# A change to a kernel

A Trainium2 kernel in raw Bass. Each change is traced through the code before it is run; then its result is given, and at the end why.

## The inputs

From the reference program:

~~~python
D_MODEL = 1024
BATCH = 1
SEQ = 1024
DEPTH = 1
DEC_BATCH = 1
DEC_SEQ = 64
PAST_LEN = 512
CHUNK = 64
HEAD_DIM = 64
A_HEADS = 8
A_KV = 2
IDX_HEADS = 4
IDX_DIM = 64
TOPK_MAX = 256
Q_BLOCK = 128
B_HEADS = 8
B_KV = 2
WINDOW = 128
W_CHUNKS = WINDOW // CHUNK
A_WIDTH = A_HEADS * HEAD_DIM
B_WIDTH = B_HEADS * HEAD_DIM
N_BUCKETS = 32
MAX_DISTANCE = 1024
EPS = 1e-6
NEG = -1e30
COL_NAMES = ('a_q', 'a_k', 'a_v', 'a_z', 'i_q', 'i_k', 'i_w', 'b_q', 'b_k', 'b_v', 'b_z', 'g_a', 'g_b')
COL_SIZES = (A_WIDTH, A_KV * HEAD_DIM, A_KV * HEAD_DIM, A_WIDTH, IDX_HEADS * IDX_DIM, IDX_DIM, IDX_HEADS,
             B_WIDTH, B_KV * HEAD_DIM, B_KV * HEAD_DIM, B_WIDTH, D_MODEL, D_MODEL)
IN_WIDTH = sum(COL_SIZES)
kernel_name = 'hybrid_dsa_swa_stream_step'
_drawn_inputs = setup_inputs
def setup_inputs(seed: int = 0) -> dict:
    key = jax.random.key(seed)
    ks = jax.random.split(key, 22)
    f32 = jnp.float32
    def nrm(k, shape, s=1.0):
        return s * jax.random.normal(k, shape, f32)
    wc = min(WINDOW, PAST_LEN)
    return {
        'x_prompt': nrm(ks[0], (BATCH, SEQ, D_MODEL)),
        'x_sample': nrm(ks[1], (DEC_BATCH, DEC_SEQ, D_MODEL)),
        'cache_a_k': nrm(ks[2], (DEPTH, DEC_BATCH, PAST_LEN, A_KV, HEAD_DIM)),
        'cache_a_v': nrm(ks[3], (DEPTH, DEC_BATCH, PAST_LEN, A_KV, HEAD_DIM)),
        'cache_a_ik': nrm(ks[4], (DEPTH, DEC_BATCH, PAST_LEN, IDX_DIM)),
        'cache_b_k': nrm(ks[5], (DEPTH, DEC_BATCH, wc, B_KV, HEAD_DIM)),
        'cache_b_v': nrm(ks[6], (DEPTH, DEC_BATCH, wc, B_KV, HEAD_DIM)),
        'c_prompt': nrm(ks[7], (BATCH, D_MODEL)),
        'c_sample': nrm(ks[8], (DEC_BATCH, D_MODEL)),
        'norm_g': 1.0 + nrm(ks[9], (DEPTH, D_MODEL), 0.05),
        'w_ada': nrm(ks[10], (DEPTH, D_MODEL, 3 * D_MODEL), 0.5 * D_MODEL ** -0.5),
        'b_ada': nrm(ks[11], (DEPTH, 3 * D_MODEL), 0.01),
        'w_in': nrm(ks[12], (DEPTH, D_MODEL, IN_WIDTH), D_MODEL ** -0.5),
        'a_q_norm': 1.0 + nrm(ks[13], (DEPTH, HEAD_DIM), 0.05),
        'a_k_norm': 1.0 + nrm(ks[14], (DEPTH, HEAD_DIM), 0.05),
        'b_q_norm': 1.0 + nrm(ks[15], (DEPTH, HEAD_DIM), 0.05),
        'b_k_norm': 1.0 + nrm(ks[16], (DEPTH, HEAD_DIM), 0.05),
        'b_sinks': nrm(ks[17], (DEPTH, B_HEADS)),
        'rel_bias': nrm(ks[18], (N_BUCKETS, A_HEADS + B_HEADS), 0.5),
        'w_oa': nrm(ks[19], (DEPTH, A_WIDTH, D_MODEL), A_WIDTH ** -0.5),
        'w_ob': nrm(ks[20], (DEPTH, B_WIDTH, D_MODEL), B_WIDTH ** -0.5),
        'w_out': nrm(ks[21], (DEPTH, D_MODEL, D_MODEL), D_MODEL ** -0.5),
    }
def setup_inputs(seed=0):
    import zlib
    import numpy as np
    out = dict(_drawn_inputs(seed))
    spreads = {}
    factors = {'cache_a_k': 5.068,
     'cache_a_v': 3.998,
     'cache_a_ik': 4.492,
     'b_ada': 4.099,
     'a_q_norm': 8.0,
     'b_q_norm': 43.38,
     'b_sinks': 64.0,
     'rel_bias': 6.302}
    for name, (base, spread) in spreads.items():
        noise = np.random.default_rng([zlib.crc32(name.encode()), seed]).standard_normal(out[name].shape)
        drawn = base * np.exp(spread * noise) if base else spread * noise
        out[name] = jnp.asarray(drawn.astype(out[name].dtype))
    for name, factor in factors.items():
        out[name] = (out[name] * factor).astype(out[name].dtype)
    return out
~~~

## The kernel

This version passes the check below. Parts that the changes do not touch are left out, as marked.

~~~python
import concourse.bass as bass
from concourse import mybir
from contextlib import ExitStack
F32 = mybir.dt.float32
F32R = mybir.dt.float32r
BF16 = mybir.dt.bfloat16
I32 = mybir.dt.int32
ALU = mybir.AluOpType
ACT = mybir.ActivationFunctionType
AX = mybir.AxisListType
D = 1024
KD = D // 128
SEQ, DEC, PAST, WIN = 1024, 64, 512, 128
TOK = SEQ + DEC
NT = SEQ // 128 + 1
SAMPLE = NT - 1
HD = 64
CHUNK = 64
# ... lines 19 to 22 left out
NEG_BIG = 1e30
# ... lines 24 to 34 left out
def build_program(nc, t):
    ctx = ExitStack()
    with ctx:
        def at(name, shape, dt, offset):
            return nc.alloc_sbuf_tensor_at(name, shape, dt, offset=SBUF0 + offset)
        def sem(name):
            return ctx.enter_context(nc.semaphore(name))
# ... lines 42 to 46 left out
        WB = 69632
# ... lines 48 to 50 left out
        XB = WB + 65536 + 8192
        XT = at("XT", [128, KD, TOK], F32, XB)
        IQT = at("IQT", [128, 4, TOK], F32R, XB)
        IKT = at("IKT", [128, 2, SEQ], F32R, XB + 17408)
        IKTS = at("IKTS", [128, 2, PAST + DEC], F32R, XB + 25600)
        STG2 = at("STG2", [128, 2, CW], F32, XB + 30208)
        STG = at("STG", [128, 3, CW], F32, XB)
        ZS = at("ZS", [128, 2, 384], F32, XB + 6144)
        ZC = at("ZC", [128, 2, 384], F32, XB + 9216)
        TD = at("TD", [DEC, 2, 4, 128], F32, XB + 6144)
        TD1 = at("TD1", [128, KD, CW], F32, WB + 16384)
        HS = at("HS", [128, KD, 128], F32R, XB + 20352)
        MASK = at("MASK", [128, 5184], BF16, XB + 24448)
        SCB = XB + 34816
# ... lines 65 to 76 left out
        WGATE = [at(f"WGATE{i}", [128, D], F32, XB + 12288 + 4096 * i) for i in range(2)]
        GSB = at("GSB", [128, D // 4], F32, XB + 20480)
# ... lines 79 to 87 left out
        IDF = small("IDF", [128, 128])
# ... lines 89 to 91 left out
        SINK = small("SINK", [128, 8])
# ... lines 93 to 101 left out
        SCL = small("SCL", [128, KD, 2])
        SS = small("SS", [128, NT])
        RV = at("RV", [128, NT], F32, WB + 32768 + 14336)
        RI = at("RI", [128, NT], I32, WB + 32768 + 14336 + 64)
        RT = at("RT", [128, NT], F32, WB + 32768 + 14336 + 128)
        RY = small("RY", [128, NT])
        IW = small("IW", [128, NT, 4])
        M8 = small("M8", [128, 2, 8])
        NM = small("NM", [128, 2, 8])
        DEN = small("DEN", [128, 2, 8])
        ES = small("ES", [128, 2, 8])
        SD = small("SD", [128, 8])
        RDEN = small("RDEN", [128, 2, 8])
        IN2 = [at(f"IN{i}", [128, 6, 2, HD], F32R, off[0] + 3072 * i) for i in range(2)]
        NIDX = at("NIDX", [128, 2, IDX_W], F32, off[0] + 6144)
        CIK = at("CIK", [128, 4, HD], F32, off[0] + 6144 + 2624)
        SSQ = at("SSQ", [128, NT * 20], F32, off[0] + 9792)
        RVQ = at("RVQ", [128, NT * 20], F32, off[0])
        RIQ = at("RIQ", [128, NT * 20], I32, off[0] + 768)
        RTQ = at("RTQ", [128, NT * 20], F32, off[0] + 1536)
        RYQ = at("RYQ", [128, NT * 20], F32, XB + 23552)
        assert SBUF0 + off[0] + 9792 + 720 <= 229344, off[0]
        BTA = at("BTA", [128, 8, 1024], F32, 0)
        BTB = at("BTB", [128, 8, 256], F32, 32768)
        KTAS = at("KTAS", [128, 2, PAST + DEC], F32R, 57344)
        QKV = at("QKV", [128, NAT_W], F32, WB)
        KT = at("KT", [128, 2, 2, SEQ], F32R, WB + 8192)
        QT = [at("QT0", [128, 2, 8, 128], F32R, WB + 24576), at("QT1", [128, 2, 8, 128], F32R, WB + 65536)]
# ... lines 130 to 138 stand in the diff
        VA = at("VA", [128, 8, 128], F32, 121856)
        VAS = at("VAS", [128, 5, 128], F32, 125952)
        VB = at("VB", [128, 8, 128], F32, 128512)
        VBS = at("VBS", [128, 2, 128], F32, 132608)
        XX = [at("XX0", [128, 20, HD], F32, XB + 8192), at("XX1", [128, 20, HD], F32, XB + 13312)]
        PB = [at(f"PB{i}", [128, 1024], F32, o) for i, o in enumerate((XB, XB + 4096, SCB, SCB + 4096, off[0] + 4096))]
        NPB = len(PB)
        RB = at("RB", [128, 4, 128], F32, 67584)
        ATX = at("ATX", [128, 4, DEC], F32, SCB + 16384)
        RDX = at("RDX", [128, 4, 128], F32, 67584)
        RDT = at("RDT", [8, 2, 128], F32, 133632)
        PT = [at("PT0", [128, 1024], F32, SCB + 8192), at("PT1", [128, 1024], F32, SCB + 12288),
              at("PT2", [128, 1024], F32, XB + 18432)]
        ATS = at("ATS", [128, 2, 4, 128], F32, off[0])
        CK = at("CK", [128, 5, 128], F32, off[0] + 8192)
        ZH = at("ZH", [128, KD, TOK], F32R, 0)
        ZL = at("ZL", [128, KD, TOK], F32R, 34816)
        MH = at("MH", [128, KD, TOK], F32R, 69632)
        ML = at("ML", [128, KD, TOK], F32R, 104448)
        ZST = [at(f"ZST{g}", [128, KD, GROUPS[g][1]], F32, (102400, WB, WB + 12288)[g]) for g in range(3)]
        WOH = [at("WOH0", [128, KD, 128], F32R, 135168), at("WOH1", [128, KD, 128], F32R, XB)]
        WOL = [at("WOL0", [128, KD, 128], F32R, 139264), at("WOL1", [128, KD, 128], F32R, XB + 4096)]
        ORAW = at("ORAW", [128, 2, KD, 128], F32, XB + 8192)
        GT = at("GT", [128, 3, 2, 384], F32, XB + 16384)
        TM = at("TM", [128, 2, 3, 384], F32, XB + 25600)
        MLP = (2, 3, 4, 5, 6, 0, 1, 7)
        GATE = at("GATE", [128, 2, D], F32, SCB)
        YW = 256
# ... lines 167 to 172 left out
        URAW = [at(f"URAW{i}", [128, KD, YW], F32, XB + 8192 * i) for i in range(2)]
# ... lines 174 to 186 left out
        btad = nc.dram_tensor("btad", [128, 8, 1024], F32).ap()
        btbd = nc.dram_tensor("btbd", [128, 8, 256], F32).ap()
# ... lines 189 to 214 left out
        gated_out = sem("gated_out")
        mrow_ready = sem("mrow_ready")
        mod_pe = sem("mod_pe")
        mod_ready = sem("mod_ready")
        bvd_out = sem("bvd_out")
        bias_out = sem("bias_out")
        h_ready = sem("h_ready")
        scl_ready = sem("scl_ready")
        hh_done = sem("hh_done")
        hl_done = sem("hl_done")
        hi_done = sem("hi_done")
        hs_ready = sem("hs_ready")
        lo_done = sem("lo_done")
        idx_pe = sem("idx_pe")
        idx_evac = sem("idx_evac")
        idx_hi = sem("idx_hi")
        idx_lo = sem("idx_lo")
        idx_t = sem("idx_t")
        idx_tev = sem("idx_tev")
        ik_out = [sem(f"ik_out{i}") for i in range(2)]
        score_pe = sem("score_pe")
        relu_done = sem("relu_done")
        acc_done = sem("acc_done")
        sel_step = sem("sel_step")
        mask_done = sem("mask_done")
        piece_pe = sem("piece_pe")
        piece_ev = sem("piece_ev")
        nat_copied = sem("nat_copied")
# ... lines 243 to 248 stand in the diff
        rest_in = sem("rest_in")
        bta_in = sem("bta_in")
        btp_in = [sem(f"btp_in{i}") for i in range(2)]
        zt_in = [sem(f"zt_in{i}") for i in range(2)]
        qkv_in = sem("qkv_in")
        rms_ready = sem("rms_ready")
        xg_ready = sem("xg_ready")
        xn4_ready = sem("xn4_ready")
        split_hi = sem("split_hi")
        k_out = sem("k_out")
        copy_out = sem("copy_out")
        qk_pe = sem("qk_pe")
        min_done = sem("min_done")
        exp_done = sem("exp_done")
        tr_pe = sem("tr_pe")
        tev_dve = sem("tev_dve")
        tev_act = sem("tev_act")
        pv_pe = sem("pv_pe")
        sink_sum = sem("sink_sum")
        sink_act = sem("sink_act")
        rden_done = sem("rden_done")
        rdd_out = [sem(f"rdd_out{i}") for i in range(2)]
        rb_in = sem("rb_in")
        zr_done = sem("zr_done")
        att_done = sem("att_done")
        att_out = [sem(f"att_out{i}") for i in range(2)]
        z_in = [sem(f"z_in{i}") for i in range(3)]
        uq_in = [sem(f"uq_in{i}") for i in range(2)]
# ... lines 277 to 297 left out
        for tt in range(2, NT):
# ... lines 299 to 302 left out
        for tt in range(NT):
# ... lines 304 to 310 left out
        def tcols(tt):
            return slice(128 * tt, 128 * tt + rows_of(tt))
        CHUNKS = [("idx", 0, IDX_W)]
# ... lines 314 to 316 left out
        NCH = len(CHUNKS)
        PIECES = []
        for c in range(1, NCH):
# ... lines 320 to 324 left out
        PEND = [len([1 for c, _, _ in PIECES if c <= e]) for e in range(NCH)]
# ... lines 326 to 347 left out
        UNITS = [(tt, br, h) for tt in range(NT) for br in range(2) for h in (SPAIRS if tt == SAMPLE else HEADS)]
# ... lines 349 to 351 left out
        AZ = [(0, 0), (0, 1), (1, 0), (1, 1), (2, 0), (2, 1)]
# ... lines 353 to 355 left out
        def unit_keys(u):
            tt, br, _ = UNITS[u]
            return keys_b(tt) if br else keys_of(tt)
# ... lines 359 to 385 left out
        for tt in range(NT):
# ... lines 387 to 432 left out
        def split_parts(x):
# ... lines 434 to 442 left out
            if tt == SAMPLE:
                return [(dst[:, 0, c:c + r], dst[:, 1, c:c + r], src[:, br, 0:r])
                        for br, (dst, c) in enumerate(((KTAS, PAST), (KTBS, WIN)))]
            return [(KT[:, :, 0, tcols(tt)], KT[:, :, 1, tcols(tt)], src[:, 0:2, :])]
        def split_high(act, x):
            act.wait_ge(tr_pe, TIDX[x] + 1)
            if x == ("Q", 1, 0):
                act.wait_ge(lo_done, KD * NCH)
# ... lines 451 to 462 left out
        def t_evac(eng, copy, x, done):
# ... lines 464 to 485 left out
            elif x[0] == "R" and x[1] in RGX:
# ... lines 487 to 493 left out
                last = nc.vector.tensor_tensor(dst, bank(4 + q % 3)[:, 0:4 * r].rearrange("p (b n) -> p b n", b=4), ats(g), ALU.mult)
# ... lines 495 to 500 left out
        def rsqrt_chain(link, out, ss, v, i, tmp, scale):
            link(nc.vector.tensor_scalar(v, ss, scale, EPS, ALU.mult, ALU.add))
            link(nc.vector.tensor_scalar(i, v.bitcast(I32), 1, None, ALU.arith_shift_right))
            link(nc.vector.tensor_scalar(i, i, -1.0, float(0x5F3759DF), ALU.mult, ALU.add))
            for step in range(3):
                y = out if step else i.bitcast(F32)
                link(nc.vector.tensor_tensor(tmp, y, y, ALU.mult))
                link(nc.vector.tensor_tensor(tmp, tmp, v, ALU.mult))
                link(nc.vector.tensor_scalar(tmp, tmp, -0.5, 1.5, ALU.mult, ALU.add))
                link(nc.vector.tensor_tensor(out, y, tmp, ALU.mult))
        def token_scale(eng, k, a, b):
            for m0, m1, j in ((a, min(b, SEQ), 0), (SEQ, b, 1)):
                if m0 < m1:
                    x = XT[:, k, m0:m1]
                    if eng is nc.vector:
                        last = nc.vector.tensor_scalar(x, x, SCL[:, k, j:j + 1], MOD[:, k, j:j + 1], ALU.mult, ALU.add)
# ... lines 517 to 523 left out
        def _(sp):
            def raw_load(n):
                c, k = n // KD, n % KD
                if c >= NCH:
# ... lines 528 to 553 left out
            for dst, src in ((IDF[:], t["ident"]), (NG[:], t["ng_cols"]), (BADA[:], t["bada_cols"])):
# ... lines 555 to 557 left out
            for k in range(KD):
                wada_load(0, k)
                if k == 2:
                    for dst, src in ((RELB[:], t["rel_bias"]), (ONEH[:], t["onehot"]), (GAM[:], t["gammas"]), (SINK[:], t["sinks"])):
# ... lines 562 to 591 left out
            for p, (c, j, w) in enumerate(PIECES):
# ... lines 593 to 603 left out
                    sp.dma_start(snat[tcols(w[1]), CW * (c - 1):CW * c], STG[0:r, q % 3, :]).then_inc(stg_out[q % 3], 16)
                else:
                    b = 4 * (c - 4) + w[1]
                    g0, gn = GROUPS[w[2]]
                    sp.dma_start(gz[128 * b:128 * (b + 1), g0:g0 + gn], STG[:, q % 3, 0:gn]).then_inc(stg_out[q % 3], 16)
                if j < KD:
                    raw_load(KD * (c + 1) + j + 4)
                if c == 3 and j in (7, 8):
                    wgate_load(j - 7)
                if p in GATE_AT:
                    wgate_load(GATE_AT[p] + 2)
                if p == ZP[GK]:
                    sp.wait_ge(gate_sb, 1)
                    for b in range(4):
                        sp.dma_start(gated[:, 256 * b:256 * (b + 1)], GSB[32 * b:32 * b + 2, :]).then_inc(gated_out, 16)
                if c == NCH - 1 and j == 0:
                    sp.wait_ge(piece_pe, PEND[NCH - 2])
                    for i in range(3):
                        sp.wait_ge(stg_out[i], 16 * ((PEND[3] - NT) // 3))
                    for i in range(2):
                        sp.wait_ge(stg2_out[i], 16 * ((NT + 1 - i) // 2))
                    sp.dma_start(QKV[:], snat[tcols(0), :]).then_inc(qkv_in, 16)
                    for dst, src in ((t["pa_v"], snat[0:SEQ, 640:768]), (t["sa_v"], snat[SEQ:TOK, 640:768]),
                                     (t["pb_v"], snat[SEQ - WIN:SEQ, 1408:1536]),
                                     (t["sb_v"][0:WIN - DEC, :], t["cache_bv"][DEC:WIN, :]),
                                     (t["sb_v"][WIN - DEC:WIN, :], snat[SEQ:TOK, 1408:1536]),
                                     (t["sb_k"][0:WIN - DEC, :], t["cache_bk"][DEC:WIN, :])):
                        sp.dma_start(dst, src).then_inc(copy_out, 16)
# ... lines 632 to 639 stand in the diff
                    sp.dma_start(VA0[:], snat[0:128, 640:768]).then_inc(kva_in, 16)
                if c == NCH - 1 and j == 8:
                    sp.wait_ge(xn4_ready, 1)
                    sp.dma_start(t["pa_k"][tcols(0), :], XX[0][:, 8:10, :]).then_inc(k_out, 16)
            sp.wait_ge(piece_pe, NP)
            vp = snat[0:SEQ, :].rearrange("(n p) c -> p n c", p=128)
            sp.dma_start(BTB[:], btbd).then_inc(kvb_in, 16)
            sp.dma_start(VB[:], vp[:, :, 1408:1536]).then_inc(kvb_in, 16)
            sp.dma_start(BTA[:, :, 768:1024], btad[:, :, 768:1024]).then_inc(kvc_in, 16)
            sp.dma_start(VA[:], vp[:, :, 640:768]).then_inc(kvc_in, 16)
            for dst, src in ((CK[:, 0:4, :], t["cache_ak"].rearrange("(n p) c -> p n c", p=128)), (CK[:, 4, :], t["cache_bk"]),
                             (VAS[:, 0:4, :], t["cache_av"].rearrange("(n p) c -> p n c", p=128)),
                             (VAS[0:DEC, 4, :], snat[SEQ:TOK, 640:768]),
                             (VBS[:, 0, :], t["cache_bv"]), (VBS[0:DEC, 1, :], snat[SEQ:TOK, 1408:1536])):
                sp.dma_start(dst, src).then_inc(rest_in, 16)
            for i in range(3):
                sp.wait_ge(stg_out[i], 16 * NST[i])
            wo_v = t["w_o"].rearrange("(k p) n -> p k n", p=128)
            att_v = attd.rearrange("(k p) n -> p k n", p=128)
            wout_v = t["w_out"].rearrange("(k p) n -> p k n", p=128)
            def o_load(j):
                if j >= KD:
                    return
                if j >= 2:
                    sp.wait_ge(ow_lo, j - 1)
                sp.dma_start(ORAW[:, j % 2, :, :], wo_v[:, :, 128 * j:128 * (j + 1)]).then_inc(oraw_in[j % 2], 16)
            def g_load(i):
                j, g = OPROJ[i]
                g0, gn = GROUPS[g]
                for b in range(2):
                    sp.dma_start(GT[:, (i + 2) % 3, b, 0:gn], gz[D * (1 + b) + 128 * j:D * (1 + b) + 128 * (j + 1), g0:g0 + gn]).then_inc(g_in[i % 3], 16)
            for s in range(S0, S1):
                if s == NU + 1:
                    sp.wait_ge(exp_done, NU)
                    g_load(0)
                if s in BT_AT:
                    tt = BT_AT[s]
                    if tt >= 3:
                        sp.wait_ge(min_done, 16 * (tt - 1) + 1)
                    sp.dma_start(BTA[:, :, 896 - 128 * tt:1024 - 128 * tt], btad[:, :, 896 - 128 * tt:1024 - 128 * tt]).then_inc(bta_in, 16)
                tt = prep(s, LOAD_AT)
                if tt is not None and tt >= 2:
                    sp.wait_ge(xg_ready, tt)
                    sp.dma_start(QKV[0:rows_of(tt), :], snat[tcols(tt), :]).then_inc(qkv_in, 16)
                if s in ZT_AT:
                    g = ZT_AT[s]
                    r = rows_of(g // 2)
                    if g == 2 * SAMPLE + 1:
                        sp.wait_ge(min_done, 8)
                    elif g >= 2:
                        sp.wait_ge(att_out[g % 2], 16 * (g // 2))
                    sp.dma_start(ats(g), gz[512 * (g % 2):512 * (g % 2) + 512, tcols(g // 2)].rearrange("(b p) n -> p b n", p=128)).then_inc(zt_in[g % 2], 16)
                if s in RB_AT:
                    g = RB_AT[s]
                    n = nh(g // 2)
                    wait_evac(sp, TIDX[("R", g, 0)])
                    sp.dma_start(rdd[g, 0:n, :], RDT[0:n, g % 2, :]).then_inc(rdd_out[g % 2], 16)
                if s - 1 in RB_AT:
                    g = RB_AT[s - 1]
                    r = rows_of(g // 2)
                    sp.wait_ge(rdd_out[g % 2], 16 * (g // 2 + 1))
                    if g >= 1:
                        sp.wait_ge(zr_done, g)
                    for kv in range(2):
                        sp.dma_start(RB[HD * kv:HD * (kv + 1), :, 0:r],
# ... lines 705 to 716 left out
                if s in OUT_AT:
                    g = OUT_AT[s]
                    tt, br = g // 2, g % 2
# ... lines 720 to 723 left out
                    sp.dma_start(attd[512 * br:512 * (br + 1), tcols(tt)].rearrange("(b p) n -> p b n", p=128),
# ... lines 725 to 733 left out
            for i in range(3 * KD):
# ... lines 735 to 739 left out
                if i == 6:
                    sp.wait_ge(gated_out, 64)
# ... lines 742 to 785 left out
        def _(pool):
            def w_lo(n):
                c, k = n // KD, n % KD
                if c >= NCH:
# ... lines 790 to 821 left out
                    nc.gpsimd.tensor_tensor(slot[0:r, 0:4, 1, :], NIDX[0:r, i % 2, 0:256].rearrange("p (h d) -> p h d", h=4),
                                            slot[0:r, 0:4, 0, :].bitcast(F32), ALU.subtract)
                    k_nat = NIDX[0:r, i % 2, 256:320]
                else:
                    k_nat = CIK[:, i - NT, :]
                for b in range(2):
                    last = nc.gpsimd.tensor_tensor(slot[0:r, 5, b, :], k_nat, slot[0:r, 4, 0, :].bitcast(F32), ALU.subtract)
                last.then_inc(idx_lo, 1)
                if i < KD - W_FIRST:
                    w_lo(KD + W_FIRST + i)
                if i >= NT:
                    for n in range(2):
                        w_lo(2 * KD + 2 * (i - NT) + n)
            for p, (c, j, w) in enumerate(PIECES):
                if c == 1:
                    continue
                if packed(p):
                    add_halves(c, p)
                if w[0] == "z":
                    z = ZP.index(p)
                    q = STG_Q[p]
                    gn = GROUPS[w[2]][1]
                    pool.wait_ge(piece_ev, p + 1)
                    pool.wait_ge(stg_out[q % 3], 16 * (q // 3))
                    nc.gpsimd.tensor_tensor(STG[:, q % 3, 0:gn], ZS[:, z % 2, 0:gn], ZC[:, z % 2, 0:gn], ALU.mult).then_inc(z_pool, 1)
                if j < KD:
                    w_lo(KD * (c + 1) + j)
            pool.wait_ge(z_pool, len(ZP))
            def wo_low(j):
# ... lines 851 to 856 stand in the diff
                if tt is not None:
                    r = rows_of(tt)
                    x = XX[tt % 2][0:r, :, :]
                    pool.wait_ge(qkv_in, 16 * (tt + 1))
                    if tt >= 2:
                        pool.wait_ge(k_out, 16 * k_stores(tt - 2))
                        pool.wait_ge(tr_pe, TIDX[("Q", tt - 2, 1)] + 1)
                    for g, (c0, h0) in enumerate(((0, 0), (512, 8), (768, 10), (1280, 18))):
                        if g % 2:
                            last = nc.gpsimd.tensor_tensor(x[:, h0:h0 + 2, :], QKV[0:r, c0:c0 + 128].rearrange("p (h d) -> p h d", h=2),
                                                           GAM[0:r, g:g + 1, :].broadcast_to([r, 2, HD]), ALU.mult)
                        else:
                            nc.gpsimd.tensor_tensor(x[:, h0:h0 + 8, :].rearrange("p (j k) d -> p k j d", k=2),
                                                    QKV[0:r, c0:c0 + 512].rearrange("p (k j d) -> p k j d", k=2, j=4),
                                                    GAM[0:r, g:g + 1, :].unsqueeze(1).broadcast_to([r, 2, 4, HD]), ALU.mult)
                    last.then_inc(xg_ready, 1)
                    pool.wait_ge(xg_ready, tt + 1)
                    nc.gpsimd.tensor_tensor(x, x, RYQ[0:r, 20 * tt:20 * tt + 20].unsqueeze(2).broadcast_to([r, 20, HD]), ALU.mult).then_inc(xn4_ready, 1)
                if s == NU - 1:
                    wo_low(0)
                if s in ZR_AT:
                    g = ZR_AT[s]
                    r = rows_of(g // 2)
                    pool.wait_ge(att_done, g + 1)
                    pool.wait_ge(rb_in, 32 * (g + 1))
                    z = ATS[:, g % 2, :, 0:r]
                    nc.gpsimd.tensor_tensor(z, z, RB[:, :, 0:r], ALU.mult).then_inc(zr_done, 1)
            wo_low(1)
# ... lines 885 to 907 left out
        def _(act):
            def w_hi(n):
                c, k = n // KD, n % KD
                if c >= NCH:
# ... lines 912 to 930 left out
            for q in range(2 * NT):
                tt, half = q // 2, q % 2
                r = rows_of(tt)
                act.wait_ge(xt_pe, q + 1)
                nc.scalar.activation(XT[:, 4 * half:4 * half + 4, tcols(tt)],
# ... lines 936 to 1025 left out
            def bias_table(j):
                if j < 4:
                    cols, dst, first = slice(256 * j, 256 * j + 256), btad, 127 + 256 * j
                else:
                    cols, dst, first = slice(0, 256), btbd, 8 * BIAS_L + 895
                act.wait_ge(bvd_out, 16)
                nc.scalar.dma_start(dst[:, :, cols].rearrange("p h j -> h p j"),
                                    bass.AP(bvd.tensor, first, [[BIAS_L, 8], [-1, 128], [1, 256]])).then_inc(bias_out, 16)
# ... lines 1034 to 1061 left out
            def attention_high(q):
                g, half = AZ[q]
# ... lines 1064 to 1068 left out
                ks = slice(4 * half, 4 * half + 4)
# ... lines 1070 to 1075 left out
            for s in range(S0, S1):
                if s == U8 - 12:
                    z_load(0)
                if s == U8 - 7:
                    act.wait_ge(min_done, U8 - 8)
                    for i in range(2):
                        nc.scalar.dma_start(BTAP[DEC * i:DEC * (i + 1), :, :], btad.rearrange("p (a b) j -> p a b j", b=2)[0:DEC, :, i, 384:384 + PAST + DEC]
                                            ).then_inc(btp_in[0], 16)
                if s == U8 - 4:
                    act.wait_ge(pv_pe, (U8 - 8) // 2)
                    for i in range(2):
                        nc.scalar.dma_start(BTBP[DEC * i:DEC * (i + 1), :, :], btbd.rearrange("p (a b) j -> p a b j", b=2)[0:DEC, :, i, 0:WIN + DEC]
# ... lines 1088 to 1096 left out
                if s == 0:
                    nc.scalar.activation(ES[:, 1, :], IDF[:, 0:8], ACT.Exp)
                    act.wait_ge(mask_done, NT)
                if s == NU:
                    act.wait_ge(sink_sum, NT)
# ... lines 1102 to 1107 left out
                if 0 <= s < NU:
                    u = s
                    tt, br, h = UNITS[u]
                    r, nk = 128, unit_keys(u)
                    act.wait_ge(min_done, u + 1)
                    nc.scalar.activation(PB[u % NPB][0:r, 0:nk], PB[u % NPB][0:r, 0:nk], ACT.Exp, scale=-1.0,
                                         bias=NM[0:r, br, h:h + 1], accum_out=DEN[0:r, br, h:h + 1]).then_inc(exp_done, 1)
# ... lines 1115 to 1123 left out
                if s in SINK_AT and s < NU:
                    tt = SINK_AT[s]
                    act.wait_ge(sink_sum, tt + 1)
# ... lines 1127 to 1174 left out
        def _(dve):
            V = nc.vector
            steps = [0]
            def link(ins):
                steps[0] += 1
                ins.then_inc(dve_step, 1)
                dve.wait_ge(dve_step, steps[0])
            V.memset(ONE[:], 1.0)
            link(V.memset(CSIL[:], 0.0))
            V.memset(SS[:], 1.0).then_inc(ss_set, 1)
            dve.wait_ge(c_sig, 1)
            V.tensor_tensor(CSIL[:, :, 0:2], CS[:], CG[:], ALU.mult).then_inc(c_ready, 1)
            dve.wait_ge(ss_set, 1)
            for a, b in ((0, 4), (4, NT)):
                for tt in range(a, b):
# ... lines 1190 to 1193 left out
                    link(V.tensor_tensor_reduce(out=SQJ[0:r, :], in0=XNAT[tt][0:r, :], in1=XNAT[tt][0:r, :], scale=1.0,
                                                scalar=0.0, op0=ALU.mult, op1=ALU.add, accum_out=SS[0:r, tt:tt + 1]))
                dve.wait_ge(sq_act, len([tt for tt in SQ_ACT if tt < b]))
                rsqrt_chain(link, RY[:, a:b], SS[:, a:b], RV[:, a:b], RI[:, a:b], RT[:, a:b], 1.0 / D)
                for tt in range(a, b):
                    r = rows_of(tt)
                    V.tensor_scalar(XNAT[tt][0:r, :], XNAT[tt][0:r, :], RY[0:r, tt:tt + 1], None, ALU.mult).then_inc(xn_ready, 1)
            dve.wait_ge(consts_in, 16 * N_SMALL)
            dve.wait_ge(late_in, 16 * N_LATE)
            V.tensor_copy(IDR[:], IDF[:])
            V.tensor_copy(IDB[:], IDF[:]).then_inc(ident_ready, 1)
            V.tensor_scalar(NSINK[:], SINK[:], -1.0, None, ALU.mult)
            V.memset(SSQ[:], 1.0)
            for i in range(3):
                n = min(512, BIAS_L - 512 * i)
                dve.wait_ge(bias_pe, i + 1)
                V.tensor_scalar(BV[:, 512 * i:512 * i + n], bank((4, 5, 7)[i])[0:16, 0:n], -1.0, None, ALU.mult).then_inc(bias_sb, 1)
            def modulation(f):
                ks = slice(4 * f, 4 * f + 4)
# ... lines 1213 to 1216 left out
                for kind in range(2):
                    mk = slice(8 * kind + 4 * f, 8 * kind + 4 * f + 4)
# ... lines 1219 to 1222 left out
                V.scalar_tensor_tensor(out=SCL[:, ks, :], in0=MOD[:, 8 + 4 * f:12 + 4 * f, :], scalar=1.0,
                                       in1=NG[:, ks].unsqueeze(2).broadcast_to([128, 4, 2]), op0=ALU.add, op1=ALU.mult).then_inc(scl_ready, 1)
# ... lines 1225 to 1252 left out
            def scores(tt):
                r, nk = rows_of(tt), keys_of(tt)
                out = SC[0:r, SOFF[tt]:SOFF[tt] + nk]
                for h in range(4):
# ... lines 1257 to 1259 left out
                    if h == 0:
                        last = V.tensor_scalar(out, v, IW[0:r, tt, 0:1], None, ALU.mult)
                    else:
                        dve.wait_ge(acc_done, n)
                        last = V.scalar_tensor_tensor(out=out, in0=v, scalar=IW[0:r, tt, h:h + 1], in1=out, op0=ALU.mult, op1=ALU.add)
                    last.then_inc(acc_done, 1)
                if tt != SAMPLE:
                    dve.wait_ge(acc_done, SHEADS.index((tt, 3)) + 1)
                    link(V.memset(SC[0:CHUNK, SOFF[tt] + nk - CHUNK:SOFF[tt] + nk], -NEG_BIG))
# ... lines 1269 to 1281 left out
                    dve.wait_ge(sel_step, 2 * n * unroll)
                    dve.sem_clear(sel_step)
                if last:
                    for tt in tiles:
                        mask(tt)
            def mask(tt):
                r, nk = rows_of(tt), keys_of(tt)
                V.tensor_scalar(MASK[0:r, MOFF[tt]:MOFF[tt] + nk], SC[0:r, SOFF[tt]:SOFF[tt] + nk],
                                -2.0e38, NEG_BIG, ALU.is_gt, ALU.mult).then_inc(mask_done, 1)
            for i in range(1, NT + 1):
                if i < NT:
                    idx_high(i)
                if 2 <= i - 1 < SAMPLE:
                    scores(i - 1)
            dve.wait_ge(acc_done, SHEADS.index((SAMPLE - 1, 3)) + 1)
            pick_rounds((2, 3), EARLY_ROUNDS, 4, last=False)
            scores(SAMPLE)
            dve.wait_ge(acc_done, len(SHEADS))
            for tt in range(2):
                nk = keys_of(tt)
                link(V.memset(MASK[:, MOFF[tt]:MOFF[tt] + nk], 0.0))
                V.memset(MASK[0:CHUNK, MOFF[tt] + nk - CHUNK:MOFF[tt] + nk], NEG_BIG).then_inc(mask_done, 1)
            for i in range(2):
                dve.wait_ge(stg2_out[i], 16 * ((NT + 1 - i) // 2))
            link(V.memset(MASK[DEC:128, MOFF[SAMPLE]:MOFF[SAMPLE] + PAST + DEC], 0.0))
            pick_rounds((2, 3), KSEL // 8 - EARLY_ROUNDS, 4)
            for pair in ((4, 5), (6, 7)):
                pick_rounds(pair, KSEL // 8, 4)
            dve.wait_ge(piece_ev, PEND[3])
# ... lines 1311 to 1316 stand in the diff
                ks = slice(4 * half, 4 * half + 4)
                g0, gn = GROUPS[g]
                dve.wait_ge(az_hi, q + 1)
                V.tensor_tensor(ZL[:, ks, g0:g0 + gn], ZST[g][:, ks, :], ZH[:, ks, g0:g0 + gn].bitcast(F32), ALU.subtract).then_inc(az_lo, 1)
            for s in range(S0, S1):
                if s == 0:
                    dve.wait_ge(gated_out, 64)
                    dve.wait_ge(kva_in, 48)
# ... lines 1325 to 1340 stand in the diff
                    dve.wait_ge(bta_in, 16 * (s // 16 - 1))
                if s == U8:
                    dve.wait_ge(btp_in[0], 32)
                if s == GEND[2 * SAMPLE]:
                    dve.wait_ge(btp_in[1], 32)
                if s in FIN_AT:
                    g = FIN_AT[s]
                    r = rows_of(g // 2)
                    dve.wait_ge(pv_pe, GEND[g] // 2)
                    dve.wait_ge(zt_in[g % 2], 16 * (g // 2 + 1))
                    z = ats(g)
                    V.tensor_tensor(z, bank(7)[:, 0:4 * r].rearrange("p (b n) -> p b n", b=4), z, ALU.mult).then_inc(att_done, 1)
                if 0 <= s < NU:
                    u = s
                    tt, br, h = UNITS[u]
                    r, nk = 128, unit_keys(u)
                    if br == 0:
                        j0 = 896 - 128 * tt
                        bias = BTAP[:, h, :] if tt == SAMPLE else BTA[:, h, j0:j0 + nk] if tt else BT0[h // 4][:, h % 4, :]
                        init = 3.0e38
                    else:
                        j0 = 128 if tt == 0 else 0
                        bias = BTBP[:, h, :] if tt == SAMPLE else BTB[:, h, j0:j0 + nk]
                        init = (NSINKP if tt == SAMPLE else NSINK)[:, h:h + 1]
                    dve.wait_ge(qk_pe, u + 1)
                    if u >= NPB:
                        dve.wait_ge(tr_pe, last_t(u - NPB) + 1)
                    v = scores_of(u)[:, 0:nk]
                    V.tensor_tensor_reduce(out=PB[u % NPB][0:r, 0:nk], in0=v, in1=bias, scale=1.0, scalar=init,
                                           op0=ALU.add, op1=ALU.min, accum_out=NM[0:r, br, h:h + 1]).then_inc(min_done, 1)
                if s in SINK_AT:
# ... lines 1372 to 1376 left out
                    V.tensor_tensor(SD[:, 0:n], NM[:, 1, 0:n], (SINKP if tt == SAMPLE else SINK)[:], ALU.add).then_inc(sink_sum, 1)
# ... lines 1378 to 1382 left out
                if s in RD_AT:
                    g = RD_AT[s]
                    tt, br = g // 2, g % 2
                    n = nh(tt)
                    dve.wait_ge(exp_done, GEND[g])
                    if br:
                        dve.wait_ge(sink_act, tt + 1)
                        link(V.tensor_tensor(DEN[:, 1, 0:n], DEN[:, 1, 0:n], ES[:, 0, 0:n], ALU.add))
                    if g in RGX:
                        dve.wait_ge(zr_done, 2 * SAMPLE - 1)
                        dve.wait_ge(tr_pe, TIDX[("R", g - 1, 0)] + 1)
                        V.reciprocal(RDX[:, 0:n // 2, :].rearrange("p b (k d) -> p b k d", k=2),
                                     DEN[:, br, 0:n].rearrange("p (k b) -> p b k", k=2).unsqueeze(3).broadcast_to([128, n // 2, 2, HD])).then_inc(rden_done, 1)
                    else:
                        if g >= 2:
                            dve.wait_ge(tr_pe, TIDX[("R", g - 2, 0)] + 1)
                        V.reciprocal(RDEN[:, br, 0:n], DEN[:, br, 0:n]).then_inc(rden_done, 1)
# ... lines 1400 to 1408 left out
            for i in range(3 * KD):
# ... lines 1410 to 1415 left out
                V.tensor_tensor(TM[:, i % 2, 0, 0:gn], bank(2 * (i % 2))[:, 0:gn], GT[:, (i + 2) % 3, 0, 0:gn], ALU.mult)
                link(V.tensor_tensor(TM[:, i % 2, 1, 0:gn], bank(2 * (i % 2) + 1)[:, 0:gn], GT[:, (i + 2) % 3, 1, 0:gn], ALU.mult))
# ... lines 1418 to 1422 left out
            for i, (c, tt) in enumerate(YITEMS):
# ... lines 1424 to 1427 left out
                if tt == SAMPLE:
                    dve.wait_ge(y_up, c + 1)
                    link(V.tensor_tensor(YS[:, c % 2, :], bank(4 + i % 3)[0:r, 0:YW], YS[:, c % 2, :], ALU.add))
                    V.tensor_tensor(YT[0:r, i % 3, :], YS[:, c % 2, :], GATE[0:r, 1, YW * c:YW * (c + 1)], ALU.mult).then_inc(y_mul, 1)
                    continue
                V.tensor_tensor(YT[0:r, i % 3, :], bank(4 + i % 3)[0:r, 0:YW],
                                GATE[0:r, 0, YW * c:YW * (c + 1)], ALU.mult).then_inc(y_mul, 1)
        @block.tensor
        def _(pe):
# ... lines 1437 to 1448 left out
            def mod_transposes(f):
                pe.wait_ge(mrow_ready, f + 1)
                for b in range(2):
                    last = T.transpose(bank(6 + f)[:, 128 * b:128 * (b + 1)], MROW[:, f, 128 * b:128 * (b + 1)], IDF[:])
# ... lines 1453 to 1477 left out
            def x_transposes(tt):
                r = rows_of(tt)
                pe.wait_ge(xn_ready, tt + 1)
                for half in range(2):
                    q = 2 * tt + half
                    if q >= 2:
                        pe.wait_ge(xt_evac, q - 1)
                    for b in range(4):
                        k = 4 * half + b
                        last = T.transpose(bank(q % 2)[:, 128 * b:128 * b + r], XNAT[tt][0:r, 128 * k:128 * (k + 1)], IDF[0:r, 0:r])
# ... lines 1488 to 1521 left out
            def piece(p, quarters=range(4)):
# ... lines 1523 to 1537 left out
                for k in range(2 * quarters[0], 2 * quarters[-1] + 2):
# ... lines 1539 to 1544 left out
                    else:
                        g0, gn = GROUPS[w[2]]
                        bc = slice(128 * w[1], 128 * (w[1] + 1))
# ... lines 1548 to 1589 left out
            def transposes(x):
# ... lines 1591 to 1596 left out
                if x[0] == "P":
# ... lines 1598 to 1601 left out
                    for v in (u, u + 1)[0:1 + paired(u)]:
                        for b in range(4 * x[2], min(4 * x[2] + 4, (nk + 127) // 128)):
                            m, c = min(128, nk - 128 * b), p_col(v, b) % 512
                            last = T.transpose(out[0:m, c:c + r], PB[v % NPB][0:r, 128 * b:128 * b + m], IDF[0:r, 0:r])
                elif x[0] == "R" and x[1] in RGX:
                    g, n = x[1], nh(x[1] // 2)
                    pe.wait_ge(rden_done, g + 1)
                    for b in range(n // 2):
                        last = T.transpose(out[:, 128 * b:128 * (b + 1)], RDX[:, b, :], IDF[:])
                elif x[0] == "R":
                    g, n = x[1], nh(x[1] // 2)
                    pe.wait_ge(rden_done, g + 1)
                    last = T.transpose(out[0:n, 0:128], RDEN[:, g % 2, 0:n], IDF[:])
                elif x[0] == "C":
                    last = T.transpose(out[:, 0:128], CK[:, x[1], :], IDF[:])
                else:
# ... lines 1618 to 1620 left out
                    for b, h0 in enumerate(first):
                        last = T.transpose(out[:, 128 * b:128 * b + r],
                                           XX[x[1] % 2][0:r, h0:h0 + 2, :].rearrange("p a d -> p (a d)"), IDF[0:r, 0:r])
                last.then_inc(tr_pe, 1)
            for p in range(NT + 1, NP):
                piece(p)
                if p in GATE_AT:
                    ada_gate(GATE_AT[p])
                for n in EARLY_AT.get(p, ()):
                    transposes(TQ[n][1])
            def score_pair(first):
                tt, br, h = UNITS[first]
                nk = unit_keys(first)
                if h == 0:
                    wait_evacs(pe, TIDX[("Q", tt, br)])
                if scores_free(first) > 0:
                    pe.wait_ge(min_done, scores_free(first))
                if br == 0:
                    keys, k0 = (KTAS if tt == SAMPLE else KT[:, 0]), 0
                else:
                    keys, k0 = (KTBS, 0) if tt == SAMPLE else (KT[:, 1], 128 * max(tt - 1, 0))
                last = {}
                for b in range(0, nk, 512):
                    m = min(512, nk - b)
                    for n, (pq, pk) in enumerate(((0, 0), (1, 0), (0, 1))):
                        for u in (first, first + 1):
                            half = slice(HD * (u % 2), HD * (u % 2) + HD)
                            if tt == SAMPLE:
                                q = QTP[half, pq, 4 * br + 2 * h:4 * br + 2 * h + 2, :].rearrange("p a n -> p (a n)")
# ... lines 1650 to 1658 stand in the diff
                            last[u] = T.matmul(scores_of(u)[:, b:b + m], ident, MASK[:, MOFF[tt] + b:MOFF[tt] + b + m], start=False, stop=True)
                    last[u].then_inc(qk_pe, 1)
            def alone(u):
                return max(unit_keys(u), unit_keys(u - 2) if u >= 2 else 0) > 512
            pe.wait_ge(piece_ev, NP)
            pe.wait_ge(mask_done, NT)
            for s in range(S0, S1):
                if s == 0:
                    pe.wait_ge(kva_in, 48)
                if s == 8:
                    pe.wait_ge(kvb_in, 32)
                if s == 16:
                    pe.wait_ge(kvc_in, 32)
                if s == 32:
                    pe.wait_ge(rest_in, 96)
                if 0 <= s < NU and s % 2 == 0 and alone(s):
                    score_pair(s)
                if 0 <= s + 1 < NU and s % 2 and not alone(s + 1):
                    score_pair(s + 1)
                for x in TP[s]:
                    if TIDX[x] >= EARLY_T:
                        transposes(x)
                if 0 <= s - 4 < NU and s % 2 == 1:
                    u = s - 5
                    tt, br, h = UNITS[u]
                    r, nk = 128, unit_keys(u)
                    wait_evacs(pe, last_t(u + 1))
                    g = 2 * tt + br
# ... lines 1687 to 1689 left out
                    for b in range(kb):
                        m = min(128, nk - 128 * b)
                        for kv in range(2):
                            half = slice(HD * kv, HD * (kv + 1))
                            if br == 0:
                                v = VAS[0:m, b, half] if tt == SAMPLE else VA[0:m, b, half] if tt else VA0[:, half]
                            else:
                                v = VBS[0:m, b, half] if tt == SAMPLE else VB[0:m, max(tt - 1, 0) + b, half]
                            last = T.matmul(PS[half, 7, 128 * h:128 * h + r], v, PT[PSLOT[u + kv] % 3][0:m, p_col(u + kv, b):p_col(u + kv, b) + r],
# ... lines 1699 to 1784 left out
~~~

## The check

Each version is built for the chip and then run in the instruction-level simulator with its race detector on. The run must end, and the outputs must be finite and agree with the reference within bounds. A version can fail by a data race, a semaphore race, a deadlock, NaN or inf, wrong values, a read of memory that it has not written, or a refusal by the build. The simulator fills memory that was never written with NaN and refuses most reads of bytes that still belong to an earlier tile. The race detector takes semaphore waits and drains, with what follows from them, as order. Queue order serves between TensorE's matmuls and transposes, except in the row-tile case below; on another engine it does not order a compute instruction's write after an earlier compute instruction's read, whatever the distance. It also counts as data races, when nothing orders them, two engines on one PSUM bank and 32-partition quadrant, reads included; two matmuls from different row tiles of one tiling mode into one bank and quadrant; and two Pool instructions in which different Q7 cores both read or both write the same 16 partitions, the cores being counted from each operand's start partition. A wait on an engine's compute instruction covers its earlier compute instructions. Most reads of SBUF or PSUM bytes last written under another tensor's name are refused, padding included.

## Change 1, to the kernel above

~~~diff
--- before.py
+++ after.py
@@ -130,9 +130,10 @@
         QTP = at("QTP", [128, 2, 8, DEC], F32R, WB + 24576)
         BTAP = at("BTAP", [128, 4, PAST + DEC], F32, 23552)
         BTBP = at("BTBP", [128, 4, WIN + DEC], F32, 121856)
-        IDP = at("IDP", [128, 2, DEC], BF16, 66560)
-        SINKP = at("SINKP", [128, 4], F32, 66816)
-        NSINKP = at("NSINKP", [128, 4], F32, 66848)
+        IDP = at("IDP", [128, 2, DEC], BF16, XB + 22528)
+        SINKP = at("SINKP", [128, 4], F32, XB + 22784)
+        NSINKP = at("NSINKP", [128, 4], F32, XB + 22816)
+        CORNER = at("CORNER", [128, 8, CHUNK], F32, XB + 18432)
         BT0 = [at("BT0A", [128, 4, 128], F32, WB + 6144), at("BT0B", [128, 4, 128], F32, SCB + 16384)]
         VA0 = at("VA0", [128, 128], F32, SCB + 18432)
         KTBS = at("KTBS", [128, 2, WIN + DEC], F32R, 118784)
@@ -243,6 +244,8 @@
         z_pool = sem("z_pool")
         stg2_out = [sem(f"stg2_out{i}") for i in range(2)]
         stg_out = [sem(f"stg_out{i}") for i in range(3)]
+        corner_set = sem("corner_set")
+        corner_out = sem("corner_out")
         kva_in = sem("kva_in")
         kvb_in = sem("kvb_in")
         kvc_in = sem("kvc_in")
@@ -632,8 +635,14 @@
                 if c == NCH - 1 and j == 3:
                     sp.wait_ge(xg_ready, 1)
                     sp.dma_start(QKV[:], snat[tcols(1), :]).then_inc(qkv_in, 16)
+                if c == NCH - 1 and j == 4:
+                    sp.wait_ge(bias_out, 16 * 5)
+                    sp.wait_ge(corner_set, 1)
+                    sp.dma_start(btad[0:CHUNK, :, 960:1024], CORNER[0:CHUNK, :, :]).then_inc(corner_out, 16)
+                    sp.dma_start(btbd[0:CHUNK, :, 192:256], CORNER[0:CHUNK, :, :]).then_inc(corner_out, 16)
+                    sp.dma_start(btbd[CHUNK:128, :, 0:64], CORNER[CHUNK:128, :, :]).then_inc(corner_out, 16)
                 if c == NCH - 1 and j == 9:
-                    sp.wait_ge(bias_out, 16 * 5)
+                    sp.wait_ge(corner_out, 48)
                     sp.dma_start(BT0[0][:], btad[:, 0:4, 896:1024]).then_inc(kva_in, 16)
                     sp.wait_ge(mask_done, NT)
                     sp.dma_start(BT0[1][:], btad[:, 4:8, 896:1024]).then_inc(kva_in, 16)
@@ -851,6 +860,7 @@
                 pool.wait_ge(ow_hi, j + 1)
                 nc.gpsimd.tensor_tensor(WOL[j % 2][:], ORAW[:, j % 2, :, :], WOH[j % 2][:].bitcast(F32), ALU.subtract).then_inc(ow_lo, 1)
             pool.wait_ge(wgate_pe, GK)
+            nc.gpsimd.memset(CORNER[:], NEG_BIG).then_inc(corner_set, 1)
             pool.wait_ge(rms_ready, 1)
             for s in range(S0, S1):
                 tt = prep(s, NORM_AT)
@@ -1311,6 +1321,13 @@
             rsqrt_chain(link, RYQ[:], SSQ[:], RVQ[:], RIQ[:], RTQ[:], 1.0 / HD)
             ry = RYQ[:].rearrange("p (t h) -> p t h", h=10)[:, :, 0:8]
             V.tensor_scalar(ry, ry, -HD ** -0.5, None, ALU.mult).then_inc(rms_ready, 1)
+            dve.wait_ge(gated_out, 64)
+            V.memset(IDP[DEC:128, :, :], 0.0)
+            for i in range(2):
+                V.tensor_copy(IDP[0:DEC, i, :], IDF[0:DEC, 0:DEC])
+                half = slice(DEC * i, DEC * (i + 1))
+                V.tensor_copy(SINKP[half, :], SINK[half, :].rearrange("p (a b) -> p a b", b=2)[:, :, i])
+                link(V.tensor_scalar(NSINKP[half, :], SINK[half, :].rearrange("p (a b) -> p a b", b=2)[:, :, i], -1.0, None, ALU.mult))
             pick_rounds((SAMPLE,), KSEL_S // 8, 3)
             def attention_low(q):
                 g, half = AZ[q]
@@ -1325,16 +1342,8 @@
                     for i in range(3):
                         dve.wait_ge(stg_out[i], 16 * NST[i])
                     dve.wait_ge(mask_done, NT)
-                if s == 6:
+                if s == 8:
                     dve.wait_ge(kvb_in, 32)
-                    for i in range(2):
-                        V.tensor_copy(IDP[0:DEC, i, :], IDF[0:DEC, 0:DEC])
-                        half = slice(DEC * i, DEC * (i + 1))
-                        V.tensor_copy(SINKP[half, :], SINK[half, :].rearrange("p (a b) -> p a b", b=2)[:, :, i])
-                        V.tensor_scalar(NSINKP[half, :], SINK[half, :].rearrange("p (a b) -> p a b", b=2)[:, :, i], -1.0, None, ALU.mult)
-                    V.memset(IDP[DEC:128, :, :], 0.0)
-                    V.memset(BTB[0:CHUNK, :, 192:256], NEG_BIG)
-                    link(V.memset(BTB[CHUNK:128, :, 0:64], NEG_BIG))
                 if s == 16:
                     dve.wait_ge(kvc_in, 32)
                 if s % 16 == 0 and 32 <= s < U8:
@@ -1650,9 +1659,9 @@
                             else:
                                 q = QT[tt % 2][half, pq, 4 * br + h, :]
                             last[u] = T.matmul(scores_of(u)[:, b:b + m], q, keys[half, pk, k0 + b:k0 + b + m],
-                                               start=(n == 0), stop=(n == 2 and br == 1))
+                                               start=(n == 0), stop=(n == 2 and (br == 1 or tt < 2)))
                 for u in (first, first + 1):
-                    if br == 0:
+                    if br == 0 and tt >= 2:
                         ident = IDP[:].rearrange("p a n -> p (a n)") if tt == SAMPLE else IDB[:]
                         for b in range(0, nk, 512):
                             m = min(512, nk - b)
~~~

### Trace

1. The hunks in order.
 - Addresses: `IDP`, `SINKP`, `NSINKP` move from 66560.. to XB+22528, XB+22784, XB+22816. New `CORNER` takes 8\*64\*4 = 2048 bytes at XB+18432.
 - New semaphores `corner_set`, `corner_out`.
 - SP, last chunk, j == 4: three DMAs copy `CORNER` into DRAM `btad`/`btbd`. At j == 9 the `bias_out` wait becomes `corner_out` 48.
 - Pool: a memset of `CORNER` after `wgate_pe`, before `rms_ready`.
 - DVE: after `rms_ready`, a wait on `gated_out` 64, then the IDP/SINKP/NSINKP fill.
 - DVE loop: the fill and two `BTB` memsets go; the `kvb_in` wait moves from s = 6 to s = 8.
 - PE: no mask matmul for br 0 with tt < 2; `stop` moves to n == 2 there.

2. Neighbours of the new addresses, as offsets from XB. `PT[2]` is 18432..22528, `WGATE[1]` 16384..20480, `GSB` 20480..21504, `HS` 20352..24448, `IKT` 17408..25600, `RYQ` 23552..24272, `XX[1]` 13312..18432. Late, `GT` is 16384 + 3\*2\*384\*4 = 16384..25600, in slots of 3072: 16384, 19456 and 22528. So `CORNER` shares bytes with `WGATE[1]` and `PT[2]`. IDP (22528..22784), SINKP (22784..22800) and NSINKP (22816..22832) lie inside `GT` slot 2.

3. Does the `CORNER` memset overwrite something still read? It follows `pool.wait_ge(wgate_pe, GK)`, the existing guard before Pool writes `XX`, which itself overlaps both `WGATE` slots. The earlier owners HS and IKT share bytes with `WGATE[1]`, whose load already had to follow them. The operand is an SBUF memset over 128 partitions, legal on Pool. No conflict is visible.

4. Do the DMAs read `CORNER` before it is set, or `PT[2]` overwrite it too soon? SP has `sp.wait_ge(corner_set, 1)`. All three copies complete before `sp.wait_ge(corner_out, 48)`, and the first `kva_in` DMA is issued after that. PE and DVE both wait `kva_in` 48 at s = 0, before the first minimum, exp or P transpose, so every `PT[2]` write follows. This closes.

5. Can SP block forever at j == 4? SP already waits `xg_ready` 1 at j == 3, and Pool raises `xg_ready` after the memset in its program, so `corner_set` adds no new dependency. `bias_out` 80 is wanted at j == 4 instead of j == 9. The places where ACT calls `bias_table` are left out, so that shift cannot be settled on the printed lines.

6. Can DVE block at `gated_out` 64? SP issues those four DMAs at `p == ZP[GK]` after `gate_sb`. `rms_ready` is raised before the wait, so `xg_ready` is not held up. The printed DVE code between here and the old wait at s = 0 raises no `gate_sb`, and PE's pieces do not need the sample mask. No cycle appears.

7. DRAM order and columns. The corner DMAs wait for all five bias tables. The three targets are disjoint. For tt the slice starts at 896-128\*tt with 128\*(tt+1) columns, so its last 64 are always 960:1024. For `BTB`, 192:256 on rows 0:64 and 0:64 on rows 64:128 match the removed memsets. The sample takes 384:960 of `btad` and 0:192 of `btbd` on rows 0:64, which miss every corner. For tt >= 2 the corner adds 1e30 on top of the mask's own 1e30: finite, and exp gives 0.

8. tt 0 and 1 without the mask matmul. `MASK` there was zero except the corner, which the table now carries. Unit 0..7 uses `BT0` from `btad[..., 896:1024]`, loaded after `corner_out`. The tt = 1 columns 768:1024 come in the later `kvc_in` load. The group starts at n == 0 and stops at n == 2. Values hold.

9. `kvb_in` at s = 8: the first `BTB` use is unit 8, (0, 1, 0), at s = 8. The wait precedes it in the same step. This closes.

10. The new fill: IDP rows 64:128 get zero, rows 0:64 get two identities, and SINKP/NSINKP get both halves. `link` waits for the last one, which covers the earlier ones. `RYQ`, also inside HS and IKT, is written by DVE just before, so those regions are free by then. PE reads IDP only after `mask_done` NT, whose sample increment follows the fill.

11. Who takes the bytes afterwards? SP at `s == NU + 1` runs `sp.wait_ge(exp_done, NU)` and `g_load(0)`, which writes `GT[:, (0 + 2) % 3, b, 0:gn]`: slot 2, from XB+22528. For b = 0, fp32 index 64..67 of that row is exactly SINKP, and every group is wider than 68 tokens. Is every read of the moved tensors ordered before it?
 - IDP: mask matmuls precede `qk_pe`, then `min_done`, then `exp_done` NU. Ordered.
 - NSINKP: `init` of the minima, up to unit NU-1. The last exp waits `min_done` NU. Ordered.
 - SINKP: `V.tensor_tensor(SD[:, 0:n], NM[:, 1, 0:n], (SINKP if tt == SAMPLE else SINK)[:], ALU.add).then_inc(sink_sum, 1)`.

12. The SINKP read for the sample takes `NM[:, 1, 0:4]`, and column 3 is produced by the minimum of the last unit, (SAMPLE, 1, 3), u = NU-1. The read is therefore after that minimum on DVE. A wait on an instruction covers only earlier ones, so `min_done` NU does not cover it. The last exp waits only `min_done` NU; ACT takes `sink_sum` NT at `s == NU`, after `exp_done` NU has been raised. SP's wait at NU+1 thus leaves the SINKP read unordered.

13. Could an earlier SP wait supply the order? It would need to reach `sink_sum` NT or a later DVE increment, directly or through another engine. `att_done` of group 2\*SAMPLE needs PV of units up to NU-5, issued at s = NU-1, and in DVE's step the FIN block stands before the SINK block. Group 2\*SAMPLE+1 finishes later still. SP lines 705 to 716 and 720 to 723 are left out, but no printed wait before `g_load(0)` reaches past `sink_sum`. At the old address 66816 the `GT` load did not touch SINKP, so `exp_done` was enough. The Trainium skill describes engines as independent, ordered only by semaphores, so nothing else helps.

14. Weighing: the corner path, fill and columns close. The early `bias_out` wait is unsettled. The fault that follows from printed lines is the DMA write of `GT` slot 2 against the DVE read of SINKP near s = NU. It exists on every schedule as a missing order, so a data race is forecast.

Verdict before the run: it fails with a data race (chance of passing: 17 in 100).

### Result

The version failed with a data race.

~~~text
RaceCondition: Single-core race (core 0)
WRITE(GT_189) without proper synchronization with prior op READ(SINKP_150) which is DVE instruction #1050, but this WRITE is only synchronized with DVE instructions through #1048. The current op is SDMA packets on HWDGE queue of SP (qSPDynamicHW) engines 0,1,2,3,4,5,6,7,8,9,10,11,12,13,14,15 (#358 on engine 0).
Prior Instruction I-4930 : DVE TensorTensor wait:S[sink_act]>=8 out=[dt.float32@SD_128_set:[[8, 128], [1, 4]]] in=[dt.float32@NM_125_set+8:[[16, 128], [1, 4]], dt.float32@SINKP_150_set:[[4, 128], [1, 4]]] op=AluOpType.add  update:S[sink_sum]++1
Current Instruction I-871 :  SP DMACopy wait:S[exp_done]>=136 out=[dt.float32@GT_189_set+1536:[[2304, 128], [1, 384]]] in=[dt.float32@gz_set+1114112:[[1088, 128], [1, 384]]] queue=qSPDynamicHW mode=Copy oob_is_err=True cce_op=AluOpType.bypass single_packet=False ant_dge_precooked=True  update:S[g_in0]+=16
~~~

## Trying a fix

Steps 11 to 13 found this. DVE #1050 is the `SINKP` read raising `sink_sum`; SP's `GT` write, waiting `exp_done` 136, is ordered only through DVE #1048. SP must also wait for `sink_sum` NT; this keeps the new address.

~~~diff
--- before.py
+++ after.py
@@ -681,4 +681,5 @@
                 if s == NU + 1:
                     sp.wait_ge(exp_done, NU)
+                    sp.wait_ge(sink_sum, NT)
                     g_load(0)
                 if s in BT_AT:
~~~

The wait counts the increment of the instruction that reads `SINKP`, so the `GT` write follows the read. ACT already needs the same count at `s == NU`, and that DVE instruction waits for `sink_act` 8, not for SP's later loads, so a deadlock is unlikely. The remaining risk is a hidden race at the moved addresses or in left-out tail lines; the printed readers of IDP and NSINKP are covered by `exp_done`. Chance of passing: 91 in 100.

The patched version passed the check.

The run confirms the order: with `sp.wait_ge(sink_sum, NT)` before `g_load(0)` the check passes, so no deadlock and no further race showed; the version was not run on a chip. The patch cures the fault and keeps all of change 1. It gives up the overlap of the first `GT` load, and of what SP issues after it, with the sample's sink add and with the FIN product before it on DVE. The corner copies and the moved fill passed together with it, and no run tested them singly.

## Why change 1 failed

The rule that decides the case is in the check's text: a wait on an engine's compute instruction covers its earlier compute instructions, and so not a later one. The `SD` add comes after the last minimum on DVE and raises only `sink_sum`, so a wait that reaches DVE through `min_done` stops short of it.

At the old 66816 `GT` did not reach `SINKP`, so `exp_done` sufficed.

The Trainium skill's architecture page calls unsynchronised access to the same memory a real hazard. On a chip a late add would take gate data as sinks; DMA latency probably hides it in most runs (not run).

The trace in hindsight. Steps 11 to 13 decided it, and they hold. The count of 136 in the message fits the recount of units (8 × 2 × 8 + 2 × 4). Step 5 left the earlier `bias_out` wait open, since the calls to `bias_table` are left out; the patched version keeps that wait and passes, so in the simulator it does not hang. Step 13 leaned on unprinted `FIN_AT` and `SINK_AT` and on left-out SP lines; the message confirms that none of them supplied the order. Step 11's width for all groups rests on unprinted `GROUPS`; the message shows 384 for this one.

To carry over. When a small tensor moves into bytes that a late DMA load reuses, check that the load's waits cover every reader of the tensor, the last one on each engine included, and not merely an instruction shortly before that reader on the same engine.
